# Modulated transformer layer with a product-key expert feed-forward

A Trainium2 kernel in Tile, and a series of changes to it. Each change is traced through the code, then its result is given.

The feed-forward part routes each token through 8 heads of 16 experts: `route_head` finds the experts on the vector engine, and `scatter` adds their gates into the zeroed DRAM tables `gtab` with accumulating indirect transfers on the `gpsimd` queue. Meanwhile the loop over 128 blocks computes one hidden row per partition and block with split-precision matmuls, and `u_evac` puts it through `Gelu` into `hid0` and `hid1`, or into `late`. Generators run by `tick` interleave side work with these blocks: `gating` multiplies rows by their gates, records the row maxima in `fl` and stores the rows in `hid`, and `late_gates` treats the last 8 rows in place. `make_lists` then turns `fl` into row numbers `hidx` and `vidx`, by which the second product gathers the used rows of `hid` and `w_v`. Tile derives the semaphores from the traced order of accesses, and `pin` keeps chosen instructions in program order.

## The inputs

The reference program's inputs, by name, type and shape:

~~~text
x: float32 [1, 256, 2048]
c: float32 [1, 2048]
w_ada: float32 [1, 2048, 12288]
b_ada: float32 [1, 12288]
norm_mix: float32 [1, 2048]
norm_ffn: float32 [1, 2048]
w_in: float32 [1, 2048, 12368]
lb_logits: float32 [2, 1024]
hgrn_gain: float32 [1, 128]
w_up_a: float32 [1, 1024, 2048]
w_up_b: float32 [1, 1024, 2048]
w_out: float32 [1, 2048, 2048]
peer_w_q: float32 [1, 2048, 2048]
peer_keys: float32 [1, 8, 2, 128, 128]
peer_u: float32 [1, 16384, 2048]
peer_v: float32 [1, 16384, 2048]
final_norm: float32 [2048]
~~~

## The kernel

This version passes the check below. Parts that the changes do not touch are left out, as marked.

~~~python
from collections import deque
from contextlib import ExitStack
import concourse.bass as bass
import concourse.tile as tile
from concourse import mybir
from concourse.masks import make_identity
F32 = mybir.dt.float32
F32R = mybir.dt.float32r
BF16 = mybir.dt.bfloat16
U8 = mybir.dt.uint8
U32 = mybir.dt.uint32
I32 = mybir.dt.int32
AF = mybir.ActivationFunctionType
ALU = mybir.AluOpType
AX = mybir.AxisListType
PSUM = bass.MemoryType.PSUM
DRAM = bass.MemoryType.DRAM
P = 128
T = 256
D = 2048
KT = D // P
NH = 8
EPS = 1e-6
IDX_SCALE = (64 * 16) ** -0.5
ATT_SCALE = 128 ** -0.5
NOT_ADMISSIBLE = -3.0e38
TAKEN = -3.4e38
BETWEEN = -3.2e38
MASKED = -1.0e30
LEVELS = (64, 32, 16, 8, 4, 2, 1)
LATER = object()
NS = 120
SLOTS = 86
OVER = 16
END0 = 70
BEGIN1 = 14
RING = 72
J_ROUTED = 36
J_TILE = (64, 106)
class Feed:
    def __init__(self, nc, raw_pools, hi, lo, ahead):
        self.nc, self.hi_pool, self.lo_pool = nc, hi, lo
        self.raw_pools = raw_pools
        self.ahead = ahead
        self.todo = deque()
        self.loaded = deque()
        self.ready = deque()
        self.n = 0
        self.nraw = 0
        self.pin = None
        self.pool_every = 0
    def add(self, aps):
        self.todo.extend(aps)
    def raw(self, ap):
        pool = self.raw_pools[self.nraw % len(self.raw_pools)]
        self.nraw += 1
        t = pool.tile([P, 1024], F32, tag="raw", name="raw")
        i = self.nc.sync.dma_start(t, ap)
        if self.pin:
            self.pin(i)
        return t
    def load(self):
        self.loaded.append(self.raw(self.todo.popleft()))
    def _split(self):
        if not self.loaded:
            self.load()
        raw = self.loaded.popleft()
        hi = self.hi_pool.tile([P, 1024], F32R, tag="hi", name="hi")
        lo = self.lo_pool.tile([P, 1024], F32R, tag="lo", name="lo")
# ... lines 70 to 74 left out
        if self.pin and self.n <= 4:
            self.pin(i)
        self.ready.append((hi, lo))
    def next(self):
        while (self.todo or self.loaded) and len(self.ready) <= self.ahead:
            self._split()
        return self.ready.popleft()
def build(tc, a):
    nc = tc.nc
    root = ExitStack()
    const = root.enter_context(tc.tile_pool(name="const", bufs=1))
    raws = root.enter_context(tc.tile_pool(name="raws", bufs=3))
    his = root.enter_context(tc.tile_pool(name="his", bufs=3))
    los = root.enter_context(tc.tile_pool(name="los", bufs=3))
    hpool = root.enter_context(tc.tile_pool(name="hpool", bufs=2))
    psum = root.enter_context(tc.tile_pool(name="psum", bufs=8, space=PSUM))
    dram = root.enter_context(tc.tile_pool(name="dram", bufs=1, space=DRAM))
    def bank(name="bank"):
        return psum.tile([P, 512], F32, tag="bank", name=name)
    def mm(out, lhsT, rhs, start, stop):
        return nc.tensor.matmul(out, lhsT, rhs, start=start, stop=stop, skip_group_check=True)
    feed = Feed(nc, [raws], his, los, ahead=2)
    ident = const.tile([P, P], F32, name="ident")
    make_identity(nc, ident)
    eps_col = const.tile([P, 1], F32, name="eps_col")
    nc.vector.memset(eps_col, EPS)
    cols = const.tile([P, 2, KT], F32, name="cols")
    bada = const.tile([P, 6, KT], F32, name="bada")
    mod = const.tile([P, 6, KT], F32, name="mod")
    dots = const.tile([P, 64, 2], F32, name="dots")
    lbc = const.tile([P, 2, NH], F32, name="lbc")
    lbw = const.tile([P, 2, NH], F32, name="lbw")
    gain = const.tile([P, 1], F32, name="gain")
    ss = const.tile([P, 2, 5], F32, name="ss")
    p1 = ExitStack()
    k16 = p1.enter_context(tc.tile_pool(name="k16", bufs=7))
    more = p1.enter_context(tc.tile_pool(name="more", bufs=2))
    feed.raw_pools = [raws, more, raws, more, raws]
    def big(dt=F32, name="big"):
        return k16.tile([P, 4096], dt, tag="k16", name=name)
    ctx1 = ExitStack()
    small = ctx1.enter_context(tc.tile_pool(name="small", bufs=1))
    ones_mean = small.tile([P, P], F32, name="ones_mean")
# ... lines 118 to 121 left out
    for q in range(4):
        tc.keep_in_program_order(nc.sync.dma_start(x[:, 4 * q:4 * q + 4, :], a["xT"][:, 4 * q:4 * q + 4, :]))
    nc.gpsimd.dma_start(cols, a["cols"])
    nc.gpsimd.dma_start(bada, a["bada"])
# ... lines 126 to 128 left out
    def ada_load(g):
        t = big(name="ada").rearrange("p (s k) -> p s k", s=2)
        for sec in range(2):
            tc.keep_in_program_order(nc.sync.dma_start(t[:, sec, :], a["w_ada1"][g, sec]))
        ada_tiles[g] = t
    feed.pin = tc.keep_in_program_order
    CHUNKS = (range(0, 2), range(2, 5), range(5, 10), range(10, 16))
# ... lines 136 to 139 left out
    cond = small.tile([P, D], F32, name="cond")
    warm = const.tile([P, 1], F32, name="warm")
# ... lines 142 to 144 left out
    def ada_dot(col, w, k0):
        n = w.shape[1]
        return nc.vector.scalar_tensor_tensor(w, w, 1.0, cond[:, k0:k0 + n], op0=ALU.mult, op1=ALU.mult,
                                              accum_out=col)
# ... lines 149 to 153 left out
    def warm_up(n):
        for _ in range(n):
            pin(mm(ps_warm[:, :P], ident, ident, True, True))
    warm_up(12)
    xf = x.rearrange("p k t -> p (k t)")
    for c0, c1, on_act in ((0, 1024, 0), (1024, 2048, 0), (2048, 3072, 1), (3072, 3584, 0), (3584, 4096, 1)):
        if on_act:
            pin(nc.scalar.activation(sq[:, c0:c1], xf[:, c0:c1], AF.Square))
        else:
            pin(nc.vector.tensor_mul(sq[:, c0:c1], xf[:, c0:c1], xf[:, c0:c1]))
        if c0 == 1024:
            pin(nc.vector.tensor_add(sq[:, 0:1024], sq[:, 0:1024], sq[:, 1024:2048]))
    pin(nc.vector.tensor_add(sq[:, 0:1024], sq[:, 0:1024], sq[:, 2048:3072]))
# ... lines 167 to 170 left out
    rs = small.tile([P, T], F32, tag="rs", name="rs")
    nc.scalar.activation(rs, ps_ms[:, :T], AF.Sqrt, bias=eps_col)
    nc.vector.tensor_scalar(bada[:, 1, :], bada[:, 1, :], 1.0, None, op0=ALU.add)
    nc.vector.tensor_scalar(bada[:, 4, :], bada[:, 4, :], 1.0, None, op0=ALU.add)
    hh = hpool.tile([P, KT, T], F32R, tag="h", name="h1hi")
    hl = hpool.tile([P, KT, T], F32R, tag="h", name="h1lo")
    def split(hi, lo, v, lo_eng=None):
        nc.scalar.activation(hi, v, AF.Copy)
        (lo_eng or nc.vector).tensor_sub(lo, v, hi.bitcast(F32))
    def h1_tile(n):
# ... lines 181 to 186 left out
        pin(nc.vector.tensor_scalar(mod[:, 1, n:n + 1], dots[:, n, 0:1], bada[:, 1, n:n + 1],
                                    cols[:, 0, n:n + 1], op0=ALU.add, op1=ALU.mult))
        pin(nc.vector.tensor_scalar(mod[:, 0, n:n + 1], dots[:, n, 1:2], bada[:, 0, n:n + 1], None, op0=ALU.add))
        for m in (0, 1) if n == 0 else (n + 1,):
            if m < KT:
# ... lines 192 to 195 left out
        pin(nc.vector.tensor_sub(hl[:, n, :], h, hh[:, n, :].bitcast(F32)))
    def products(out, whi, wlo, w0, rh, rl, start, stop, after=None):
        w = slice(w0, w0 + 128)
        if after is None:
            i = mm(out, whi[:, w], rh, start, False)
        else:
            with tc.issue_after(after.ins):
                i = mm(out, whi[:, w], rh, start, False)
        mm(out, whi[:, w], rl, False, False)
        mm(out, wlo[:, w], rh, False, stop)
        return i
    def ada_rest(sections):
        for sec in sections:
# ... lines 209 to 219 left out
    class Behind:
        def __init__(self, width=1):
            self.width = width
            self.waiting = deque()
            self.jobs = deque()
            self.budget = 0.0
        def add(self, *jobs):
            self.waiting.extend(jobs)
        def _fill(self):
            while self.waiting and len(self.jobs) < self.width:
                self.jobs.append(self.waiting.popleft())
        def run(self, ns):
            self.budget = min(self.budget, 0.0) + ns
            self._fill()
            for job in list(self.jobs):
                while self.budget > 0:
                    try:
                        cost = next(job)
                    except StopIteration:
                        self.jobs.remove(job)
                        self._fill()
                        break
                    if cost is LATER:
                        break
                    self.budget -= cost
        def finish(self):
            while self.jobs or self.waiting:
                self.run(1e9)
            self.budget = 0.0
    gtab = [dram.tile([P, 128 * 128], F32, name=f"gtab{tt}") for tt in range(2)]
    zeros_d = dram.tile([P, 1024], F32, name="zeros_d")
    hid = dram.tile([P, (NS + 1) * T], F32, name="hid")
    def clear_table():
        z = raws.tile([P, 1024], F32, tag="raw", name="zeros")
        nc.gpsimd.memset(z, 0.0)
        pin(nc.sync.dma_start(zeros_d, z))
        pin(nc.sync.dma_start(hid[:, NS * T:], z[:, 0:T]))
        for _ in range(32):
            yield
        for c in range(16):
            for tt in range(2):
                pin(nc.sync.dma_start(gtab[tt][:, 1024 * c:1024 * c + 1024], zeros_d))
                yield
                yield
    clearing = clear_table()
    gbg = Behind()
    state = {"j": 0, "gated": False}
    ada_bg, bg = Behind(), Behind(3)
    ada_bg.add(ada_rest((2, 4, 3)))
    have = set()
    def tick(main, side):
        next(clearing, None)
        bg.run(main)
        gbg.run(1600)
        ada_bg.run(side)
    def w_block(nunits, rh, rl, main, side, kbase=0):
        ps = bank("ps_w")
        out = ps[:, :T]
        total = nunits * 8
        for u in range(nunits):
            whi, wlo = feed.next()
            for kk in range(8):
                k = u * 8 + kk
                products(out, whi, wlo, kk * 128, rh[:, k, :], rl[:, k, :], k == 0, k == total - 1)
            tick(main, side)
        return out
    def stacked_block(main, side):
        ps = bank("ps_w")
        for u in range(2):
            whi, wlo = feed.next()
            for kk in range(8):
                k, w = u * 8 + kk, slice(kk * 128, kk * 128 + 128)
                mm(ps, whi[:, w], h2(k).rearrange("p z t -> p (z t)"), k == 0, False)
                mm(ps[:, T:], wlo[:, w], h2(k, 0), False, k == KT - 1)
            tick(main, side)
        return ps
    def s_block(rh, rl, main, side):
        ps = [bank(f"ps_s{tt}") for tt in range(2)]
        for u in range(8):
            whi, wlo = feed.next()
            for kk in range(2):
                k = 2 * u + kk
                w = slice(kk * 512, kk * 512 + 512)
                for tt in range(2):
                    ts = slice(tt * 128, tt * 128 + 128)
                    mm(ps[tt], rh[:, k, ts], whi[:, w], k == 0, False)
                    mm(ps[tt], rl[:, k, ts], whi[:, w], False, False)
                    mm(ps[tt], rh[:, k, ts], wlo[:, w], False, k == KT - 1)
            tick(main, side)
        return ps
    def units_of(src, blocks):
        feed.add([src[b, u] for b in blocks for u in range(src.shape[1])])
# ... lines 312 to 327 left out
    sgb = small.tile([P, NH, T], F32, name="sgb")
    def pair(t_, b):
        return [t_[:, b:b + 2, :].rearrange("p h t -> p (h t)")]
    into = [
        pair(qi, 0) + pair(qi, 2) + pair(qi, 4) + pair(qi, 6)
# ... lines 333 to 344 left out
    for c, ks in enumerate(CHUNKS):
        for s in range(3):
            banks = [bank(f"set{s}_{b}") for b in range(8)]
            for k in ks:
# ... lines 349 to 353 left out
                if step == 40:
                    feed.pin = None
                units = [feed.next(), feed.next()]
                if step in makes:
                    h1_tile(makes[step])
                for b in range(16):
                    whi, wlo = units[b // 8]
                    out = banks[b // 2][:, (b % 2) * T:(b % 2 + 1) * T]
                    i = products(out, whi, wlo, (b % 8) * 128, hh[:, k, :], hl[:, k, :],
                                 k == ks[0] and b % 2 == 0, k == ks[-1],
                                 after=prev if k == ks[0] and b % 2 == 1 else None)
                    prev = i
                step += 1
# ... lines 367 to 467 left out
    AHEAD = 4
# ... lines 469 to 474 left out
    W_A = (1000, 560)
# ... lines 476 to 485 left out
    W_A = (1000, 560)
    rec = None
    def recurrence():
# ... lines 489 to 512 left out
        def heads(t_, half):
            return t_[:, 4 * half:4 * half + 4, :].rearrange("p h t -> p (h t)")
        lmx = const.tile([P, NH], F32, name="lmx")
# ... lines 516 to 542 left out
            def level_products(lhs, rhs):
                pss = [bank(f"ps_at{i}").rearrange("p (h z t) -> p h z t", h=2, z=2) for i in range(2)]
                for h in range(4):
                    for z in range(2):
                        c = slice(h * 256 + z * 128, h * 256 + z * 128 + 128)
                        mm(pss[h // 2][:, h % 2, z, :], lhs[:, c], rhs[:, c], True, True)
                return pss
# ... lines 550 to 582 left out
            def take(z, li):
                pss = level_products(z, z)
                for i in range(2):
                    nc.vector.copy_predicated(
                        at[:, 2 * i:2 * i + 2, 0::2, :],
                        msk[:, li, :].rearrange("p (a b t) -> p a b t", a=1, b=1).to_broadcast([P, 2, 2, 128]),
                        pss[i])
# ... lines 590 to 658 left out
    W_A = (1500, 100)
# ... lines 660 to 669 left out
    def gt(n):
        return gt_t[:, (n % 4) * 1024:(n % 4) * 1024 + 1024].rearrange("p (z t) -> p z t", z=4)
    def gate_b(n, *side):
        nc.scalar.activation(gt(n)[:, 0, :], w_block(2, hh, hl, *side), AF.Sigmoid)
# ... lines 674 to 678 left out
    W_Y = (0, 950)
# ... lines 680 to 692 left out
    x2d = dram.tile([P, 2, D], F32, name="x2d")
    feed.add([a["w_q"][b, u] for u in range(2) for b in range(2)])
    units_of(a["w_q"], range(2, KT))
    tc.keep_in_program_order(nc.scalar.activation(warm, eps_col, AF.Sqrt))
    while 4 not in have:
        ada_bg.run(1000)
    ON_POOL = (1, 3, 5, 7, 9, 11)
    turned = []
    def turn(q):
        for tt in range(2):
            ps = bank("ps_x2")
            for i in range(4):
                nc.tensor.transpose(ps[:, i * 128:(i + 1) * 128], x2[:, 4 * q + i, tt * 128:(tt + 1) * 128], ident)
            turned.append((x2t[:, tt, 512 * q:512 * q + 512], ps))
    def turned_out():
        while turned:
            dst, ps = turned.pop()
            nc.scalar.activation(dst, ps, AF.Copy)
# ... lines 711 to 729 left out
    rs2 = small.tile([P, T], F32, tag="rs", name="rs2")
    nc.scalar.activation(rs2, ps_ms[:, :T], AF.Sqrt, bias=eps_col)
    nc.vector.reciprocal(rs2, rs2)
    h2s = [hpool.tile([P, 8, 2, T], F32R, tag="h", name="h2") for _ in range(2)]
    def h2(k, z=slice(0, 2)):
        return h2s[k // 8][:, k % 8, z, :]
    def lower(n):
        pin(nc.vector.scalar_tensor_tensor(h2(n, 1), sq2[:, n, :], mod[:, 3, n:n + 1],
                                           h2(n, 0).bitcast(F32), op0=ALU.add, op1=ALU.subtract))
# ... lines 739 to 755 left out
    kp = pa.enter_context(tc.tile_pool(name="keep", bufs=1, reuse_waits="tile"))
    late = kp.tile([P, 128 - NS, T], F32, name="late")
    vidx = kp.tile([P, SLOTS + 1], U32, name="vidx")
    hidx = kp.tile([P, SLOTS + 1], U32, name="hidx")
    bad = kp.tile([P, 1], I32, name="bad")
    pu = ExitStack()
    lists = pu.enter_context(tc.tile_pool(name="lists", bufs=1, reuse_waits="tile"))
    fl = lists.tile([P, 2, NS], F32, name="fl")
    tcol = lists.tile([P, 1], F32, name="tcol")
    nc.gpsimd.iota(tcol, pattern=[[0, 1]], base=0, channel_multiplier=1, allow_small_or_imprecise_dtypes=True)
    hid0 = pu.enter_context(tc.tile_pool(name="hid0", bufs=1, reuse_waits="tile")).tile([P, RING, 128], F32, name="hid0")
    hid1 = [pu.enter_context(tc.tile_pool(name="hid1", bufs=1, reuse_waits="tile")).tile([P, NS // 2, 128], F32, name="hid1a")]
    lows = pu.enter_context(tc.tile_pool(name="lows", bufs=2, reuse_waits="tile"))
    gates = pu.enter_context(tc.tile_pool(name="gates", bufs=NH, reuse_waits="tile"))
    route = ExitStack()
    rp = route.enter_context(tc.tile_pool(name="route", bufs=1, reuse_waits="tile"))
    r2 = route.enter_context(tc.tile_pool(name="route2", bufs=2, reuse_waits="tile"))
    keys = rp.tile([P, 16, 128], F32, name="keys")
    nc.gpsimd.dma_start(keys, a["keys"])
    iota = rp.tile([P, 16], F32, name="iota")
    nc.gpsimd.iota(iota, pattern=[[1, 16]], base=0, channel_multiplier=0, allow_small_or_imprecise_dtypes=True)
    heads_done = []
    def scatter(h, tt):
        g, addr = heads_done[h]
        for slot in range(16):
            i = nc.gpsimd.indirect_dma_start(
                out=gtab[tt].rearrange("p (x o) -> (p x) o", o=1),
                out_offset=bass.IndirectOffsetOnAxis(ap=addr[:, tt, slot:slot + 1], axis=0),
                in_=g[:, tt, slot:slot + 1], in_offset=None, compute_op=ALU.add)
            pin(i)
    def route_head(h, qT):
        ps = bank("ps_sc").rearrange("p (z f n) -> p z f n", z=2, f=2)
        for tt in range(2):
            for f in range(2):
                mm(ps[:, tt, f, :], qT[:, f, tt * 128:(tt + 1) * 128], keys[:, 2 * h + f, :], True, True)
        s = r2.tile([P, 2, 2, 128], F32, name="s_rt")
        nc.scalar.activation(s, ps, AF.Copy)
        yield 100
        topS = r2.tile([P, 2, 2, 16], F32, name="topS")
        topI = r2.tile([P, 2, 2, 16], U32, name="topI")
        best = r2.tile([P, 2, 16], F32, name="best")
        pos = r2.tile([P, 2, 16], U32, name="pos")
        for tt in range(2):
            for f in range(2):
                v, ix = topS[:, tt, f, :], topI[:, tt, f, :]
                s2 = r2.tile([P, 128], F32, name="s2_rt")
                nc.vector.max(v[:, 0:8], s[:, tt, f, :])
                nc.vector.max_index(ix[:, 0:8], v[:, 0:8], s[:, tt, f, :])
                nc.vector.match_replace(s2, v[:, 0:8], s[:, tt, f, :], TAKEN)
                nc.vector.max(v[:, 8:16], s2)
                nc.vector.max_index(ix[:, 8:16], v[:, 8:16], s2)
                yield 1000
            cd = r2.tile([P, 16, 16], F32, name="cd")
# ... lines 809 to 814 left out
            c2 = r2.tile([P, 256], F32, name="c2")
            nc.vector.max(v[:, 0:8], cf)
            nc.vector.max_index(ix[:, 0:8], v[:, 0:8], cf)
            nc.vector.match_replace(c2, v[:, 0:8], cf, TAKEN)
            yield 1340
            nc.vector.max(v[:, 8:16], c2)
            nc.vector.max_index(ix[:, 8:16], v[:, 8:16], c2)
            yield 670
        g = gates.tile([P, 2, 16], F32, name="gate")
        gs = r2.tile([P, 2, 1], F32, name="gs")
        nc.vector.tensor_sub(g, best, best[:, :, 0:1].to_broadcast([P, 2, 16]))
        nc.scalar.activation(g, g, AF.Exp)
        ab = r2.tile([P, 2, 2, 16], U32, name="ab")
        abf = r2.tile([P, 2, 2, 16], F32, name="abf")
        topF = r2.tile([P, 2, 2, 16], F32, name="topF")
        nc.vector.tensor_scalar(ab[:, :, 0, :], pos, 4, None, op0=ALU.logical_shift_right)
        nc.vector.tensor_scalar(ab[:, :, 1, :], pos, 15, None, op0=ALU.bitwise_and)
        nc.vector.tensor_copy(abf, ab)
        nc.vector.tensor_copy(topF, topI)
# ... lines 834 to 837 left out
        eq = r2.tile([P, 4, 16, 16], F32, name="eq")
# ... lines 839 to 845 left out
        ij = r2.tile([P, 2, 2, 16], F32, name="ij")
        nc.vector.tensor_reduce(ij.rearrange("p z f s -> p (z f) s"), eq, axis=AX.X, op=ALU.add)
        at = r2.tile([P, 2, 2, 16], F32, name="at")
        addr = gates.tile([P, 2, 16], U32, name="addr")
# ... lines 850 to 852 left out
        nc.vector.tensor_add(d_, d_, w_)
        nc.vector.tensor_scalar(w_, j_, 128.0, tcol, op0=ALU.mult, op1=ALU.add)
        nc.vector.scalar_tensor_tensor(addr, d_, 16384.0, w_, op0=ALU.mult, op1=ALU.add)
        yield 1700
        heads_done.append((g, addr))
        scatter(h, 0)
        if h == NH - 1:
            for hh_ in range(NH):
                scatter(hh_, 1)
    def q_block(main, side):
        ps = bank("ps_w")
        for u in range(2):
            whi, wlo = feed.next()
            for kk in range(8):
                k = u * 8 + kk
                products(ps[:, :T], whi, wlo, kk * 128, h2(k, 0), h2(k, 1), k == 0, k == KT - 1)
            tick(main, side)
        return ps[:, :T]
    def w_pair():
        pss = [bank("ps_w"), bank("ps_w")]
        for u in range(2):
            two = [feed.next(), feed.next()]
            for kk in range(8):
                k = u * 8 + kk
                for ps, (whi, wlo) in zip(pss, two):
                    products(ps[:, :T], whi, wlo, kk * 128, h2(k, 0), h2(k, 1), k == 0, k == KT - 1)
        return [ps[:, :T] for ps in pss]
    bg.width = 1
    for h in range(NH):
        qT = r2.tile([P, 2, T], F32, name="qT", bufs=NH)
        pair = w_pair() if h == 0 else None
        for f in range(2):
            nc.scalar.activation(qT[:, f, :], pair[f] if pair else q_block(900, 0), AF.Copy)
# ... lines 886 to 888 left out
    def rows_of(tt, j, n):
        if tt == 0:
            return hid0[:, j % RING:j % RING + n, :]
        return hid1[j // (NS // 2)][:, j % (NS // 2):j % (NS // 2) + n, :]
    def u_evac(j, ps):
        low = lows.tile([P, T], F32, name="low")
        nc.scalar.activation(low, ps[:, T:], AF.Copy)
        nc.vector.tensor_add(low, low, ps[:, :T])
        if j < NS:
            for tt in range(2):
                nc.scalar.activation(rows_of(tt, j, 1)[:, 0, :], low[:, tt * 128:tt * 128 + 128], AF.Gelu)
        else:
            nc.scalar.activation(late[:, j - NS, :], low, AF.Gelu)
        state["j"] = j + 1
    hid_v = hid.rearrange("p (j t) -> p j t", t=T)
    def gating(tt):
        queue = nc.sync if tt == 0 else nc.gpsimd
        loaded = deque()
        def load(n):
            if 4 * n < NS:
                t = gld.tile([P, 4, 128], F32, name="gl")
                pin(queue.dma_start(t, gtab[tt][:, 512 * n:512 * n + 512]))
                loaded.append(t)
        while state["j"] < J_TILE[tt]:
            yield LATER
        load(0)
        load(1)
        yield LATER
        yield LATER
        for n in range(NS // 4):
            while state["j"] < 4 * n + 4:
                yield LATER
            r = rows_of(tt, 4 * n, 4)
            pin(nc.vector.tensor_mul(r, r, loaded.popleft()))
            load(n + 2)
            pin(nc.vector.tensor_reduce(fl[:, tt, 4 * n:4 * n + 4], r, axis=AX.X, op=ALU.max,
                                        apply_absolute_value=True))
            pin(nc.sync.dma_start(hid_v[:, 4 * n:4 * n + 4, tt * 128:tt * 128 + 128], r))
            yield 1300
        state["gated"] = tt == 1
    def make_lists():
        w1 = lambda n, name, dt=F32: lists.tile([P, n], dt, name=name)
        iota_n = w1(128, "iota_n")
        nc.gpsimd.iota(iota_n, pattern=[[1, 128]], base=0, channel_multiplier=0, allow_small_or_imprecise_dtypes=True)
        rev = w1(NS, "rev")
        nc.vector.tensor_scalar(rev, iota_n[:, 0:NS], -1.0, float(NS), op0=ALU.mult, op1=ALU.add)
        while not state["gated"]:
            yield LATER
        b = lists.tile([P, 2, NS], F32, name="b")
        sel = lists.tile([P, 3, NS], F32, name="sel")
        key = w1(NS, "key")
        pin(nc.vector.tensor_scalar(b, fl, 0.0, None, op0=ALU.is_gt))
        any_, b0, both = sel[:, 0, :], sel[:, 1, :], sel[:, 2, :]
        nc.vector.tensor_copy(b0, b[:, 0, :])
        nc.vector.tensor_mul(both, b[:, 0, :], b[:, 1, :])
        nc.vector.tensor_tensor(any_, b[:, 0, :], b[:, 1, :], op=ALU.max)
        nc.vector.scalar_tensor_tensor(key, b0, 256.0, rev, op0=ALU.mult, op1=ALU.add)
        nc.vector.scalar_tensor_tensor(key, both, -128.0, key, op0=ALU.mult, op1=ALU.add)
        nc.vector.tensor_mul(key, key, any_)
        yield 1800
        cnt = w1(4, "cnt")
        nc.vector.tensor_reduce(cnt[:, 0:3], sel, axis=AX.X, op=ALU.add)
        ob = w1(2, "ob")
        t1 = w1(4, "t1")
        nc.vector.tensor_scalar(ob[:, 0:1], cnt[:, 0:1], float(SLOTS), 0.0, op0=ALU.subtract, op1=ALU.max)
        nc.vector.tensor_scalar(t1[:, 0:1], cnt[:, 0:1], float(SLOTS + OVER), None, op0=ALU.is_gt)
        nc.vector.tensor_scalar(t1[:, 1:2], cnt[:, 1:2], float(END0), None, op0=ALU.is_gt)
        nc.vector.tensor_sub(cnt[:, 3:4], cnt[:, 1:2], cnt[:, 2:3])
        nc.vector.tensor_scalar(t1[:, 2:3], cnt[:, 3:4], float(BEGIN1), None, op0=ALU.is_lt)
        nc.vector.tensor_reduce(ob[:, 1:2], t1[:, 0:3], axis=AX.X, op=ALU.add)
        tri = w1(128, "tri")
        ones_ = w1(128, "ones_l")
        nc.vector.tensor_scalar(tri, iota_n, tcol, None, op0=ALU.is_gt)
        nc.vector.memset(ones_, 1.0)
        ps = bank("ps_list")
        mm(ps[:, 0:2], tri, ob, True, True)
        mm(ps[:, 2:4], ones_, ob, True, True)
        yield 2000
        R = (SLOTS + OVER + 7) // 8
        lst = w1(8 * R, "lst")
        w = w1(8 * R, "w")
        hf = w1(8 * R, "hf")
        hbase = w1(1, "hbase")
        vbase = w1(1, "vbase")
        nc.vector.tensor_scalar(hbase, tcol, NS + 1.0, float(NS), op0=ALU.mult, op1=ALU.add)
        nc.vector.tensor_scalar(vbase, tcol, 128.0 * NS, None, op0=ALU.add)
        def decode(c0, c1):
            l, ww, h_ = lst[:, c0:c1], w[:, c0:c1], hf[:, c0:c1]
            nc.vector.tensor_scalar(h_, l, 128.0, -128.0, op0=ALU.is_gt, op1=ALU.mult)
            nc.vector.tensor_add(ww, l, h_)
            nc.vector.tensor_scalar(h_, ww, 128.0, -128.0, op0=ALU.is_gt, op1=ALU.mult)
            nc.vector.tensor_add(ww, ww, h_)
            c1 = min(c1, SLOTS)
            ww = w[:, c0:c1]
            nc.vector.tensor_scalar(hidx[:, c0:c1], ww, -1.0, hbase, op0=ALU.mult, op1=ALU.add)
            nc.vector.tensor_scalar(vidx[:, c0:c1], ww, -128.0, vbase, op0=ALU.mult, op1=ALU.add)
        for r in range(R):
            m = lst[:, 8 * r:8 * r + 8]
            nc.vector.max(m, key)
            nc.vector.match_replace(key, m, key, 0.0)
            yield 650
            if r == 2:
                decode(0, 24)
                yield 1700
        decode(24, 8 * R)
        yield 1900
        off = w1(4, "off")
        nc.vector.tensor_copy(off, ps[:, 0:4])
        pos = w1(OVER, "pos")
        nc.vector.tensor_scalar(pos, iota_n[:, 0:OVER], off[:, 0:1], None, op0=ALU.add)
        wp = lists.tile([P, OVER, 2], BF16, name="wp")
        wo = w[:, SLOTS:SLOTS + OVER]
        nc.vector.tensor_copy(wp[:, :, 0], wo)
        nc.vector.tensor_scalar(wp[:, :, 1], wo, 0.0, tcol, op0=ALU.is_gt, op1=ALU.mult)
        fb = w1(1, "fb")
        nc.vector.tensor_scalar(fb, off[:, 2:3], 128.0, off[:, 3:4], op0=ALU.is_gt, op1=ALU.add)
        nc.vector.tensor_copy(bad, fb)
        yield 1500
        ps2 = bank("ps_over")
        for k in range(OVER):
            oh = lists.tile([P, 128], BF16, name="oh", bufs=2)
            nc.vector.tensor_scalar(oh, iota_n, pos[:, k:k + 1], None, op0=ALU.is_equal)
            mm(ps2[:, 0:2], oh, wp[:, k, :], k == 0, k == OVER - 1)
            if k % 4 == 3:
                yield 1200
        wpo = w1(4, "wpo")
        nc.vector.tensor_copy(wpo[:, 0:2], ps2[:, 0:2])
        nc.vector.tensor_scalar(wpo[:, 2:3], wpo[:, 1:2], NS + 1.0, float(NS), op0=ALU.mult, op1=ALU.add)
        nc.vector.tensor_sub(hidx[:, SLOTS:SLOTS + 1], wpo[:, 2:3], wpo[:, 0:1])
        nc.vector.tensor_scalar(wpo[:, 3:4], wpo[:, 0:1], -128.0, 128.0 * NS, op0=ALU.mult, op1=ALU.add)
        nc.vector.tensor_add(vidx[:, SLOTS:SLOTS + 1], wpo[:, 3:4], wpo[:, 1:2])
        yield 500
    gated = dram.tile([1, D], F32, name="gated")
    def late_gates():
        for n in range(NS // 4, 32):
            ts = [gld.tile([P, 4, 128], F32, name="gl") for _ in range(2)]
            for tt in range(2):
                pin(nc.gpsimd.dma_start(ts[tt], gtab[tt][:, 512 * n:512 * n + 512]))
            while state["j"] < 4 * n + 4:
                yield LATER
            for tt in range(2):
                r = late[:, 4 * n - NS:4 * n - NS + 4, tt * 128:tt * 128 + 128]
                pin(nc.vector.tensor_mul(r, r, ts[tt]))
                yield 650
    def last_gate(cond, aw):
        nc.scalar.activation(cond, cond, AF.Silu)
        yield 200
        for m in range(KT):
            for u in range(2):
                w = aw.tile([P, 1024], F32, name="aw")
                pin(nc.sync.dma_start(w, a["w_ada2"][3, m, u]))
                nc.vector.scalar_tensor_tensor(w, w, 1.0, cond[:, 1024 * u:1024 * u + 1024], op0=ALU.mult,
                                               op1=ALU.mult, accum_out=dots[:, 48 + m, u:u + 1])
                yield 1200
        nc.vector.tensor_add(mod[:, 5, :], dots[:, 48:64, 0], dots[:, 48:64, 1])
        nc.vector.tensor_add(mod[:, 5, :], mod[:, 5, :], bada[:, 5, :])
        nc.scalar.dma_start(gated.rearrange("o (n p) -> p (o n)", p=P), mod[:, 5, :])
    pb = ExitStack()
    for j in range(128):
        if j == J_ROUTED:
            bg.finish()
            route.close()
            hid1.append(pb.enter_context(tc.tile_pool(name="hid1b", bufs=1, reuse_waits="tile")).tile(
                [P, NS // 2, 128], F32, name="hid1b"))
            gld = pb.enter_context(tc.tile_pool(name="gld", bufs=2, reuse_waits="tile"))
            aw = pb.enter_context(tc.tile_pool(name="aw", bufs=2, reuse_waits="tile"))
            cond = pb.enter_context(tc.tile_pool(name="cond2", bufs=1, reuse_waits="tile")).tile([P, D], F32, name="cond")
            nc.scalar.dma_start(cond, a["c"].to_broadcast([P, D]))
            ada_bg.add(last_gate(cond, aw))
            gbg.add(gating(0), gating(1), late_gates())
            bg.add(make_lists())
        u_evac(j, stacked_block(1400, 700))
    gbg.finish()
    ada_bg.finish()
    bg.finish()
# ... lines 1064 to 1066 left out
    vraw = pv.enter_context(tc.tile_pool(name="vraw", bufs=5, reuse_waits="tile"))
    hraw = pv.enter_context(tc.tile_pool(name="hraw", bufs=5, reuse_waits="tile"))
    vparts = pv.enter_context(tc.tile_pool(name="vparts", bufs=3, reuse_waits="tile"))
    aparts = pv.enter_context(tc.tile_pool(name="aparts", bufs=3, reuse_waits="tile"))
    misc = pv.enter_context(tc.tile_pool(name="misc", bufs=1, reuse_waits="tile"))
    grow = misc.tile([P, D], F32, name="grow")
    frow = misc.tile([P, D], F32, name="frow")
    xe = hpool.tile([P, 2, D], F32, tag="h", name="xe")
    ye = hpool.tile([P, 2, D], F32, tag="h", name="ye")
    v_rows = a["w_v"].rearrange("j p d -> (j p) d")
    hid_rows = hid.rearrange("p (j t) -> (p j) t", t=T)
    def fetch(item):
        kind, n, tiles = item
        v = vraw.tile([P, D], F32, name="v")
        if kind == "rows":
            h = hraw.tile([P, T], F32, name="hr")
            for t_, rows, ix in ((h, hid_rows, hidx), (v, v_rows, vidx)):
                pin(nc.gpsimd.indirect_dma_start(
                    out=t_, out_offset=None, in_=rows,
                    in_offset=bass.IndirectOffsetOnAxis(ap=ix[:, n:n + 1], axis=0)))
        else:
            pin(nc.sync.dma_start(v, a["w_v"][n]))
            if n >= NS:
                h = late[:, n - NS, :]
            else:
                h = hraw.tile([P, T], F32, name="hr")
                pin(nc.sync.dma_start(h, hid[:, n * T:n * T + T]))
        return v, h, tiles
    def parts_of(fetched):
        v, h, tiles = fetched
        vh = vparts.tile([P, D], F32R, name="vh")
        vl = vparts.tile([P, D], F32R, name="vl")
        ap = aparts.tile([P, 2, T], F32R, name="ap")
        t = slice(128 * tiles[0], 128 * tiles[-1] + 128)
        split(ap[:, 0, t], ap[:, 1, t], h[:, t])
        for hf in range(2):
            c = slice(1024 * hf, 1024 * hf + 1024)
            split(vh[:, c], vl[:, c], v[:, c])
        return vh, vl, ap, tiles
    def v_products(out, tt, q, parts, start, stop, keep=lambda i: i):
        vh, vl, ap, _ = parts
        t, w = slice(tt * 128, tt * 128 + 128), slice(512 * q, 512 * q + 512)
        keep(mm(out, ap[:, 0, t], vh[:, w], start, False))
        keep(mm(out, ap[:, 0, t], vl[:, w], False, False))
        keep(mm(out, ap[:, 1, t], vh[:, w], False, stop))
    def second_product(items):
        outs = [[bank(f"out{tt}{q}") for q in range(4)] for tt in range(2)]
        fresh = {(tt, q) for tt in range(2) for q in range(4)}
        AHEAD = 4
        got = deque(fetch(i) for i in items[:AHEAD])
        todo = deque(items[AHEAD:])
        def more():
            if todo:
                got.append(fetch(todo.popleft()))
# ... lines 1121 to 1157 left out
    def part(t_, tt, q):
        return t_[:, tt, 512 * q:512 * q + 512]
    def gated_sum(outs, last, junk, tt, q):
        x, y = part(xe, tt, q), part(ye, tt, q)
        for n in range(2):
            v_products(outs[tt][q], tt, q, last[n], False, n == 1, pin)
        pin(nc.vector.tensor_mul(y, outs[tt][q], grow[:, 512 * q:512 * q + 512]))
        if tt == 0:
            pin(nc.gpsimd.tensor_add(x, x, y))
        else:
            pin(nc.vector.tensor_add(x, x, y))
        pin(nc.scalar.activation(junk[:, q, :], x, AF.Square, accum_out=ss[:, tt, q:q + 1]))
    def weigh(eng, tt, q):
        pin(eng.tensor_mul(part(ye, tt, q), part(xe, tt, q), frow[:, 512 * q:512 * q + 512]))
    def scale_out(eng, tt, q):
        y, r = part(ye, tt, q), ss[:, tt, 4:5]
        if eng is nc.scalar:
            pin(nc.scalar.activation(y, y, AF.Copy, scale=r))
        else:
            pin(eng.tensor_scalar(y, y, r, None, op0=ALU.mult))
        pin(nc.sync.dma_start(part(a["out"].rearrange("z p d -> p z d"), tt, q), y))
    def root_mean(tt):
        r = ss[:, tt, 4:5]
        pin(nc.vector.tensor_reduce(r, ss[:, tt, 0:4], axis=AX.X, op=ALU.add))
        pin(nc.scalar.activation(r, r, AF.Sqrt, bias=eps_col, scale=1.0 / D))
    def inverse(tt):
        pin(nc.vector.reciprocal(ss[:, tt, 4:5], ss[:, tt, 4:5]))
    def finish(outs, last):
        pin(nc.scalar.activation(warm, eps_col, AF.Sqrt))
        junk = vraw.tile([P, 4, 512], F32, tag="v", name="junk")
# ... lines 1188 to 1222 left out
    def col(v):
        return asc(v.reshape(-1, 128).T)
    def t_blocks(w, kt):
        n = w.shape[1] // 128
        u = kt // 8
        return asc(w.reshape(u, 8, 128, n, 128).transpose(3, 0, 2, 1, 4).reshape(n, u, 128, 1024))
    def s_blocks(w):
        n = w.shape[1] // 512
        return asc(w.reshape(8, 2, 128, n, 512).transpose(3, 0, 2, 1, 4).reshape(n, 8, 128, 1024))
# ... lines 1232 to 1260 left out
def kernel(**inputs):
# ... lines 1262 to 1266 left out
    aps = {n: nc.dram_tensor(n, v.shape, mybir.dt.from_np(v.dtype), kind="ExternalInput").ap()
           for n, v in arrays.items()}
    aps["out"] = nc.dram_tensor("out", (2, 128, 2048), F32, kind="ExternalOutput").ap()
# ... lines 1270 to 1274 left out
~~~

## The check

Each version is built for the chip and then run in the instruction-level simulator with its race detector on. The run must end, and the outputs must be finite and agree with the reference within bounds. A version can fail by a data race (a PSUM bank conflict among them), a semaphore race, a deadlock, NaN or inf, wrong values, a read of memory that it has not written, or a refusal by the build. The simulator fills memory that was never written with NaN and refuses most reads of bytes that still belong to an earlier tile. Tile gives a tile its slot at its first write; tiles of one tag take their slots in the order in which the code first writes them, while other ready work may be reordered; a deadlock over slots is found when the kernel is built.

## Change 1, to the kernel above

~~~diff
--- before.py
+++ after.py
@@ -775,10 +775,17 @@
     iota = rp.tile([P, 16], F32, name="iota")
     nc.gpsimd.iota(iota, pattern=[[1, 16]], base=0, channel_multiplier=0, allow_small_or_imprecise_dtypes=True)
     heads_done = []
+    added = [[], []]
+    def after_all(i, tt):
+        for other in added[tt]:
+            tc.add_manual_dep(i.ins, other.ins.name,
+                              mybir.DependencyInfo(mybir.DependencyClass.Sync, mybir.DependencyReason.DATA),
+                              reason="additions to the same place")
     def scatter(h, tt):
         g, addr = heads_done[h]
-        for slot in range(16):
-            i = nc.gpsimd.indirect_dma_start(
+        group = f"gates{h}{tt}"
+        def add(slot):
+            return nc.gpsimd.indirect_dma_start(
                 out=gtab[tt].rearrange("p (x o) -> (p x) o", o=1),
                 out_offset=bass.IndirectOffsetOnAxis(ap=addr[:, tt, slot:slot + 1], axis=0),
                 in_=g[:, tt, slot:slot + 1], in_offset=None, compute_op=ALU.add)
~~~

The change adds the lists `added` and the helper `after_all`, and in `scatter` it replaces the loop over sixteen slots with a local function `add(slot)`. Two things are to be checked: whether `scatter` still issues all sixteen additions into `gtab[tt]` for every head, and whether the retained `pin(i)` is executed on each of those transfers.

`scatter(h, tt)` now unpacks `g, addr`, sets `group`, defines `add` and ends. No line of the function calls `add`, and the `for slot in range(16):` that issued the transfers is gone. For each of the `NH` = 8 heads and both values of `tt`, 0 of 16 additions go out.

The line `pin(i)` keeps its indentation of twelve spaces, which now places it in the body of `add`, after the `return`. It is unreachable there, and `add` itself never runs, so nothing is pinned. `after_all` has no caller either.

`gtab` therefore holds only what `clear_table` wrote: 16 blocks of 1024 columns per table, copied from `zeros_d`. `gating` multiplies rows 0 to 119 by these zeros, and `late_gates` does the same to rows 120 to 127. Every gated row is zero, whichever rows the lists name, so the second product adds nothing. The output is finite but lacks the whole expert term.

Verdict: it gives wrong values.

Result: the version gave wrong values.

~~~text
output 0 (1, 256, 2048): relative error 2.816e-01 (under 2e-2 is asked for); farthest at (0, 171, 1768): 9.538459777832031 for -120.2777328491211
~~~

## Change 2, to the kernel above

~~~diff
--- before.py
+++ after.py
@@ -762,6 +762,7 @@
     lists = pu.enter_context(tc.tile_pool(name="lists", bufs=1, reuse_waits="tile"))
     fl = lists.tile([P, 2, NS], F32, name="fl")
     tcol = lists.tile([P, 1], F32, name="tcol")
+    marker = lists.tile([P, 1], F32, name="marker")
     nc.gpsimd.iota(tcol, pattern=[[0, 1]], base=0, channel_multiplier=1, allow_small_or_imprecise_dtypes=True)
     hid0 = pu.enter_context(tc.tile_pool(name="hid0", bufs=1, reuse_waits="tile")).tile([P, RING, 128], F32, name="hid0")
     hid1 = [pu.enter_context(tc.tile_pool(name="hid1", bufs=1, reuse_waits="tile")).tile([P, NS // 2, 128], F32, name="hid1a")]
@@ -775,14 +776,32 @@
     iota = rp.tile([P, 16], F32, name="iota")
     nc.gpsimd.iota(iota, pattern=[[1, 16]], base=0, channel_multiplier=0, allow_small_or_imprecise_dtypes=True)
     heads_done = []
+    added = [[], []]
+    def after_all(i, tt):
+        for other in added[tt]:
+            tc.add_manual_dep(i.ins, other.ins.name,
+                              mybir.DependencyInfo(mybir.DependencyClass.Sync, mybir.DependencyReason.DATA),
+                              reason="additions to the same place")
     def scatter(h, tt):
         g, addr = heads_done[h]
-        for slot in range(16):
-            i = nc.gpsimd.indirect_dma_start(
+        group = f"gates{h}{tt}"
+        def add(slot):
+            return nc.gpsimd.indirect_dma_start(
                 out=gtab[tt].rearrange("p (x o) -> (p x) o", o=1),
                 out_offset=bass.IndirectOffsetOnAxis(ap=addr[:, tt, slot:slot + 1], axis=0),
                 in_=g[:, tt, slot:slot + 1], in_offset=None, compute_op=ALU.add)
-            pin(i)
+        i = pin(add(0))
+        after_all(i, tt)
+        tc.add_to_no_dep_group(group, i.ins)
+        mine = [i]
+        mark = pin(nc.gpsimd.memset(marker, 0.0))
+        for slot in range(1, 16):
+            with tc.issue_after(mark.ins):
+                i = add(slot)
+            tc.declare_no_dep(i.ins, group=group, reason="the places of one head's gates are distinct")
+            tc.add_to_no_dep_group(group, i.ins)
+            mine.append(i)
+        added[tt] = mine
     def route_head(h, qT):
         ps = bank("ps_sc").rearrange("p (z f n) -> p z f n", z=2, f=2)
         for tt in range(2):
@@ -907,7 +926,9 @@
         def load(n):
             if 4 * n < NS:
                 t = gld.tile([P, 4, 128], F32, name="gl")
-                pin(queue.dma_start(t, gtab[tt][:, 512 * n:512 * n + 512]))
+                i = pin(queue.dma_start(t, gtab[tt][:, 512 * n:512 * n + 512]))
+                if n == 0:
+                    after_all(i, tt)
                 loaded.append(t)
         while state["j"] < J_TILE[tt]:
             yield LATER
@@ -1023,7 +1044,7 @@
         for n in range(NS // 4, 32):
             ts = [gld.tile([P, 4, 128], F32, name="gl") for _ in range(2)]
             for tt in range(2):
-                pin(nc.gpsimd.dma_start(ts[tt], gtab[tt][:, 512 * n:512 * n + 512]))
+                after_all(pin(nc.gpsimd.dma_start(ts[tt], gtab[tt][:, 512 * n:512 * n + 512])), tt)
             while state["j"] < 4 * n + 4:
                 yield LATER
             for tt in range(2):
~~~

The change exempts one head's sixteen additions from mutual ordering and orders heads and readers through `after_all` and a memset of `marker`. Two things are to be checked: whether slots 1 to 15, issued behind `marker`'s memset, start only after every addition in `added[tt]` has landed, and whether all reads of `gtab[tt]` in `gating` and `late_gates` follow the last head's sixteen additions.

`add(0)` is pinned on the `gpsimd` queue, and `after_all(i, tt)` gives it a `Sync` dependency on every entry of `added[tt]`, the previous head's list (empty for head 0). The memset of `marker` is pinned behind it, and `tc.issue_after(mark.ins)` queues slots 1 to 15 behind the memset. The Trainium skill ("DMA: Bandwidth & Descriptors") states that a semaphore wait happens on the issuing sequencer before dispatch, so slot 0's wait also holds back the other fifteen. Within one head a token's sixteen experts differ and `tcol` separates the 128 tokens, so the unordered additions share no bytes.

`bg.finish()` precedes `gbg.add(gating(0), gating(1), late_gates())`, so each `added[tt]` then holds head 7's sixteen additions. In `gating` load 0 takes all sixteen dependencies, and loads 1 to 29 come behind it on the same queue. In `late_gates` each of the 4 loads takes them itself. Head 7 waited for head 6, and so on back to head 0, so readers follow all 8 × 16 additions.

Verdict: it passes the check.

Result: the version passed the check.

## Change 3, on top of change 2

~~~diff
--- before.py
+++ after.py
@@ -926,9 +926,7 @@
         def load(n):
             if 4 * n < NS:
                 t = gld.tile([P, 4, 128], F32, name="gl")
-                i = pin(queue.dma_start(t, gtab[tt][:, 512 * n:512 * n + 512]))
-                if n == 0:
-                    after_all(i, tt)
+                pin(queue.dma_start(t, gtab[tt][:, 512 * n:512 * n + 512]))
                 loaded.append(t)
         while state["j"] < J_TILE[tt]:
             yield LATER
~~~

The change removes the explicit `after_all` dependencies from the first table load in `gating`, leaving only the ordering that Tile derives. Two things are to be checked: whether the reads of `gtab[1]` on the `gpsimd` queue wait until all sixteen additions in `added[1]` have landed, and whether the reads of `gtab[0]` on the `sync` queue wait likewise for `added[0]`.

Each addition writes through `gtab[tt].rearrange("p (x o) -> (p x) o", o=1)`, a view of the whole table, so every load of 512 columns overlaps all of them. `gating(1)` loads on `gpsimd`, the queue of the additions, but the Trainium skill ("DMA: Bandwidth & Descriptors") says that sharing a queue does not order a read after a write. What orders them is the read-after-write dependency that Tile records. `declare_no_dep` names `group=group`, so it lifts dependencies only among one head's additions. The loads join no group. They keep a dependency at least on the last of the sixteen writers in `added[1]`; each DMA engine posts that one's increment only after its earlier writes, so it likely covers the other fifteen.

For `gtab[0]` the queue is `nc.sync`. Its loads are likewise outside the group, so they wait for the completion of at least the last of the sixteen writers in `added[0]`, which likely covers the others in the same way, before the sync sequencer dispatches them.

Earlier heads are covered as well: `scatter` still calls `after_all(i, tt)`, so head 7's slot 0 waited for head 6's sixteen, and so on back to head 0.

Verdict: it passes the check.

Result: the version passed the check.

## Change 4, on top of change 2

~~~diff
--- before.py
+++ after.py
@@ -37,6 +37,7 @@
 RING = 72
 J_ROUTED = 36
 J_TILE = (64, 106)
+J_LISTS = 121
 class Feed:
     def __init__(self, nc, raw_pools, hi, lo, ahead):
         self.nc, self.hi_pool, self.lo_pool = nc, hi, lo
@@ -952,8 +953,8 @@
         iota_n = w1(128, "iota_n")
         nc.gpsimd.iota(iota_n, pattern=[[1, 128]], base=0, channel_multiplier=0, allow_small_or_imprecise_dtypes=True)
         rev = w1(NS, "rev")
-        nc.vector.tensor_scalar(rev, iota_n[:, 0:NS], -1.0, float(NS), op0=ALU.mult, op1=ALU.add)
-        while not state["gated"]:
+        nc.vector.tensor_scalar(rev, iota_n[:, 0:NS], -1.0, 128.0, op0=ALU.mult, op1=ALU.add)
+        while state["j"] < J_LISTS:
             yield LATER
         b = lists.tile([P, 2, NS], F32, name="b")
         sel = lists.tile([P, 3, NS], F32, name="sel")
@@ -989,12 +990,13 @@
         lst = w1(8 * R, "lst")
         w = w1(8 * R, "w")
         hf = w1(8 * R, "hf")
+        vf = w1(8 * R, "vf")
         hbase = w1(1, "hbase")
         vbase = w1(1, "vbase")
-        nc.vector.tensor_scalar(hbase, tcol, NS + 1.0, float(NS), op0=ALU.mult, op1=ALU.add)
-        nc.vector.tensor_scalar(vbase, tcol, 128.0 * NS, None, op0=ALU.add)
+        nc.vector.tensor_scalar(hbase, tcol, 129.0, 128.0, op0=ALU.mult, op1=ALU.add)
+        nc.vector.tensor_scalar(vbase, tcol, 16384.0, None, op0=ALU.add)
         def decode(c0, c1):
-            l, ww, h_ = lst[:, c0:c1], w[:, c0:c1], hf[:, c0:c1]
+            l, ww, h_, v_ = lst[:, c0:c1], w[:, c0:c1], hf[:, c0:c1], vf[:, c0:c1]
             nc.vector.tensor_scalar(h_, l, 128.0, -128.0, op0=ALU.is_gt, op1=ALU.mult)
             nc.vector.tensor_add(ww, l, h_)
             nc.vector.tensor_scalar(h_, ww, 128.0, -128.0, op0=ALU.is_gt, op1=ALU.mult)
~~~

The change starts the list building in `make_lists` at `J_LISTS` instead of at `state["gated"]`, and renumbers `rev`, `hbase` and `vbase` on a base of 128. Two things are to be checked: whether both halves of `fl` are completely written before `make_lists` reads them, and whether `hidx` and `vidx`, including the `wpo` column, name the intended rows of `hid` and `w_v`.

`gating(tt)` writes `fl` four columns at a time in 30 groups, and group n waits until `state["j"]` reaches 4n + 4. Group 29 of `gating(0)` thus needs 120, and `gbg` has width 1, so `gating(1)` enters only afterwards. In block 120 the first tick ends `gating(0)`; in the second, `gating(1)` issues two loads and yields `LATER`. Its next resumption, in the first tick of block 121, yields `LATER` again.

`tick` calls `bg.run(main)` before `gbg.run(1600)`, and in that first tick of block 121 `make_lists` passes `while state["j"] < J_LISTS:`. Its `tensor_scalar(b, fl, 0.0, None, op0=ALU.is_gt)` reads both halves, while 0 of the 120 columns of `fl[:, 1, :]` have been written. To `fl` those bytes are unwritten memory, whether or not an earlier tile still holds them.

The indices are wrong too: `hidx` becomes 129p + j, while `hid` has 121 rows per partition; an empty `vidx` becomes 16384 + p, past `w_v`; and `wpo` keeps the base `NS`. They are formed only after `b`, so the read of `fl` is met first.

Verdict: it reads memory that it has not written, or goes out of bounds.

Result: the version read memory that it had not written, or went out of bounds.

~~~text
RuntimeError: Attempt to read data for sbuf tensor fl_9361 (id: 945) accessed memory that's potentially conflicting with
  - x2_8133 (line 115, 
~~~

## Change 5, on top of change 2

~~~diff
--- before.py
+++ after.py
@@ -1044,7 +1044,7 @@
         for n in range(NS // 4, 32):
             ts = [gld.tile([P, 4, 128], F32, name="gl") for _ in range(2)]
             for tt in range(2):
-                after_all(pin(nc.gpsimd.dma_start(ts[tt], gtab[tt][:, 512 * n:512 * n + 512])), tt)
+                pin(nc.gpsimd.dma_start(ts[tt], gtab[tt][:, 512 * n:512 * n + 512]))
             while state["j"] < 4 * n + 4:
                 yield LATER
             for tt in range(2):
~~~

The change drops the explicit `after_all` dependencies from the table loads in `late_gates` and keeps those on the first load in `gating`. Two things are to be checked: whether the `gpsimd` reads of `gtab[0]` in `late_gates` follow the landing of every addition in `added[0]`, and whether its reads of `gtab[1]` follow every addition in `added[1]`.

`late_gates` loads `gtab[0]` on `gpsimd` for n = 30 and 31. These loads join no group, so Tile's read-after-write dependency remains, at least on the last addition. A chain of waits gives the order after all sixteen. `gbg` has width 1 and `gld` two `gl` slots, so `gating(1)`'s first load takes the slot of `gating(0)`'s tile for n = 28 and waits for its `tensor_mul`. That multiply follows the one for n = 0, since the load of each later tile waits for the multiply that used its `gl` slot before, and the tile for n = 0 came from the load carrying `after_all` for `added[0]`. The loads of `late_gates` are pinned later on `gpsimd`, so they issue after that wait.

For `gtab[1]`, `gating(1)`'s load 0 is itself on `gpsimd` and depends on all sixteen additions of `added[1]`. The Trainium skill ("DMA: Bandwidth & Descriptors") places such a wait on the issuing sequencer before dispatch. Every load of `late_gates` is pinned behind it there, so it starts only after the sixteen have landed.

Verdict: it passes the check.

Result: the version passed the check.

## Change 6, to the kernel above

~~~diff
--- before.py
+++ after.py
@@ -37,6 +37,7 @@
 RING = 72
 J_ROUTED = 36
 J_TILE = (64, 106)
+J_LISTS = 121
 class Feed:
     def __init__(self, nc, raw_pools, hi, lo, ahead):
         self.nc, self.hi_pool, self.lo_pool = nc, hi, lo
@@ -248,12 +249,12 @@
             self.budget = 0.0
     gtab = [dram.tile([P, 128 * 128], F32, name=f"gtab{tt}") for tt in range(2)]
     zeros_d = dram.tile([P, 1024], F32, name="zeros_d")
-    hid = dram.tile([P, (NS + 1) * T], F32, name="hid")
+    hid = dram.tile([P, 129 * T], F32, name="hid")
     def clear_table():
         z = raws.tile([P, 1024], F32, tag="raw", name="zeros")
         nc.gpsimd.memset(z, 0.0)
         pin(nc.sync.dma_start(zeros_d, z))
-        pin(nc.sync.dma_start(hid[:, NS * T:], z[:, 0:T]))
+        pin(nc.sync.dma_start(hid[:, 128 * T:], z[:, 0:T]))
         for _ in range(32):
             yield
         for c in range(16):
@@ -931,7 +932,7 @@
         iota_n = w1(128, "iota_n")
         nc.gpsimd.iota(iota_n, pattern=[[1, 128]], base=0, channel_multiplier=0, allow_small_or_imprecise_dtypes=True)
         rev = w1(NS, "rev")
-        nc.vector.tensor_scalar(rev, iota_n[:, 0:NS], -1.0, float(NS), op0=ALU.mult, op1=ALU.add)
+        nc.vector.tensor_scalar(rev, iota_n[:, 0:NS], -1.0, 128.0, op0=ALU.mult, op1=ALU.add)
         while not state["gated"]:
             yield LATER
         b = lists.tile([P, 2, NS], F32, name="b")
@@ -968,20 +969,22 @@
         lst = w1(8 * R, "lst")
         w = w1(8 * R, "w")
         hf = w1(8 * R, "hf")
+        vf = w1(8 * R, "vf")
         hbase = w1(1, "hbase")
         vbase = w1(1, "vbase")
-        nc.vector.tensor_scalar(hbase, tcol, NS + 1.0, float(NS), op0=ALU.mult, op1=ALU.add)
-        nc.vector.tensor_scalar(vbase, tcol, 128.0 * NS, None, op0=ALU.add)
+        nc.vector.tensor_scalar(hbase, tcol, 129.0, 128.0, op0=ALU.mult, op1=ALU.add)
+        nc.vector.tensor_scalar(vbase, tcol, 16384.0, None, op0=ALU.add)
         def decode(c0, c1):
-            l, ww, h_ = lst[:, c0:c1], w[:, c0:c1], hf[:, c0:c1]
+            l, ww, h_, v_ = lst[:, c0:c1], w[:, c0:c1], hf[:, c0:c1], vf[:, c0:c1]
             nc.vector.tensor_scalar(h_, l, 128.0, -128.0, op0=ALU.is_gt, op1=ALU.mult)
             nc.vector.tensor_add(ww, l, h_)
             nc.vector.tensor_scalar(h_, ww, 128.0, -128.0, op0=ALU.is_gt, op1=ALU.mult)
             nc.vector.tensor_add(ww, ww, h_)
             c1 = min(c1, SLOTS)
-            ww = w[:, c0:c1]
+            ww, v_ = w[:, c0:c1], vf[:, c0:c1]
             nc.vector.tensor_scalar(hidx[:, c0:c1], ww, -1.0, hbase, op0=ALU.mult, op1=ALU.add)
-            nc.vector.tensor_scalar(vidx[:, c0:c1], ww, -128.0, vbase, op0=ALU.mult, op1=ALU.add)
+            nc.vector.tensor_scalar(v_, ww, 1.0, -128.0, op0=ALU.max, op1=ALU.mult)
+            nc.vector.tensor_scalar(vidx[:, c0:c1], v_, vbase, None, op0=ALU.add)
         for r in range(R):
             m = lst[:, 8 * r:8 * r + 8]
             nc.vector.max(m, key)
@@ -1013,9 +1016,10 @@
                 yield 1200
         wpo = w1(4, "wpo")
         nc.vector.tensor_copy(wpo[:, 0:2], ps2[:, 0:2])
-        nc.vector.tensor_scalar(wpo[:, 2:3], wpo[:, 1:2], NS + 1.0, float(NS), op0=ALU.mult, op1=ALU.add)
+        nc.vector.tensor_scalar(wpo[:, 2:3], wpo[:, 1:2], 129.0, 128.0, op0=ALU.mult, op1=ALU.add)
         nc.vector.tensor_sub(hidx[:, SLOTS:SLOTS + 1], wpo[:, 2:3], wpo[:, 0:1])
-        nc.vector.tensor_scalar(wpo[:, 3:4], wpo[:, 0:1], -128.0, 128.0 * NS, op0=ALU.mult, op1=ALU.add)
+        nc.vector.tensor_scalar(wpo[:, 3:4], wpo[:, 0:1], 1.0, -128.0, op0=ALU.max, op1=ALU.mult)
+        nc.vector.tensor_scalar(wpo[:, 1:2], wpo[:, 1:2], 16384.0, None, op0=ALU.add)
         nc.vector.tensor_add(vidx[:, SLOTS:SLOTS + 1], wpo[:, 3:4], wpo[:, 1:2])
         yield 500
     gated = dram.tile([1, D], F32, name="gated")
~~~

The change gives `hid` 129 rows per partition, with the zero row at 128, and recomputes the list indices on a base of 128. Two things are to be checked: whether `decode` and `wpo` give every `hidx` entry, empty ones included, a written row of `hid`, and whether every `vidx` entry stays inside `w_v` and matches its `hidx` row.

`rev` is 128 − j for j = 0 to 119, that is 9 to 128. `key` adds 0, 128 or 256 to it, and unused columns are 0. `decode` subtracts 128 at most twice, only from values above 128, so `ww` is 0 or lies in 9 to 128. `hidx` = 129p + 128 − `ww`, which is 129p + j for a used row and 129p + 128 for an empty entry. `gating` stores rows 0 to 119 and `clear_table` zeroes row 128. The unwritten rows 120 to 127 would need `ww` from 1 to 8, which never occurs. For the overflow column, 129p' + 128 − w is formed before 16384 is added to `wpo[:, 1:2]`; an empty one gives 128, partition 0's zero row.

`vidx` = 16384 + p − 128·max(`ww`, 1). For a used row that is 128j + p, the matching row of `w_v`. For an empty entry it is 16256 + p, no larger than 16383, and it meets a zero row. The `wpo` lines give the same formula with p', and p' = 0 when empty.

Verdict: it passes the check.

Result: the version passed the check.

## Change 7, on top of change 6

~~~diff
--- before.py
+++ after.py
@@ -37,7 +37,6 @@
 RING = 72
 J_ROUTED = 36
 J_TILE = (64, 106)
-J_LISTS = 121
 class Feed:
     def __init__(self, nc, raw_pools, hi, lo, ahead):
         self.nc, self.hi_pool, self.lo_pool = nc, hi, lo
@@ -271,7 +270,7 @@
     def tick(main, side):
         next(clearing, None)
         bg.run(main)
-        gbg.run(1600)
+        gbg.run(1400)
         ada_bg.run(side)
     def w_block(nunits, rh, rl, main, side, kbase=0):
         ps = bank("ps_w")
~~~

The change deletes the unused constant `J_LISTS` and lowers the budget that `tick` gives `gbg` from 1600 to 1400. Two things are to be checked: whether `gating(0)` has read and stored each row of `hid0` before `u_evac` writes the row `RING` later into its place, and whether `state["gated"]` is set before `bg.finish()` needs `make_lists` to proceed.

`u_evac(j)` writes `hid0` at j % 72, so from block 72 it replaces row j − 72. `gating(0)` passes `J_TILE[0]` = 64 in block 64, yields `LATER` in both its ticks, and begins group 0 in block 65. A group costs 1300, so the budget never falls to −1300, and 1400 more leaves it positive: every tick traces at least one ready group, two a block. Group n, ready at 4n + 4, is traced by block 65 + n/2 or 4n + 4, whichever is later. Its rows are replaced from block 4n + 72, which is later than both. The `Gelu` write is thus traced after the multiply, the maximum and the store, and Tile makes it wait for them.

Group 29 of `gating(0)` needs block 120, so `gating(1)` gets 13 working ticks, in blocks 121 to 127, and does not end in the loop. After the loop `gbg.finish()` stands before `bg.finish()`. With `state["j"]` = 128 no wait remains, `gating(1)` ends and sets `state["gated"]`, and `make_lists` then proceeds over a full `fl`.

Verdict: it passes the check.

Result: the version passed the check.
